# A change to a kernel

A Trainium2 kernel in Tile. Each change is traced through the code before it is run; then its result is given, and at the end why.

## The inputs

From the reference program:

~~~python
D_MODEL = 1024
BATCH = 1
SEQ = 512
DEPTH = 2
DEC_BATCH = 8
DEC_SEQ = 1
PAST_LEN = 1024
PAGE_SIZE = 128
N_A = DEPTH // 2
N_B = DEPTH - N_A
MEM_TOKENS = 256
MEM_HEADS = 4
MEM_W = D_MODEL // 4
MEM_HD = MEM_W // MEM_HEADS
MIX_MAIN = D_MODEL - MEM_W
RET_HEADS = 6
RET_HD = MIX_MAIN // RET_HEADS
RET_CHUNK = 128
SWA_HEADS = 12
SWA_KV_HEADS = 4
SWA_HD = MIX_MAIN // SWA_HEADS
WINDOW = 128
D_FF = 4 * D_MODEL
EPS = 1e-6
kernel_name = 'yoco_retention_swa_sink_memory_decoder'
F32 = jnp.float32
_drawn_inputs = setup_inputs
def setup_inputs(seed: int = 0) -> dict:
    key = jax.random.key(seed)
    ks = jax.random.split(key, 24)
    nrm = lambda k, shape, s: s * jax.random.normal(k, shape, jnp.float32)
    gain = lambda k, shape: 1.0 + 0.02 * jax.random.normal(k, shape, jnp.float32)
    return {
        'x_prompt': nrm(ks[0], (BATCH, SEQ, D_MODEL), 1.0),
        'x_sample': nrm(ks[1], (DEC_BATCH, DEC_SEQ, D_MODEL), 1.0),
        'cache_mem_k': nrm(ks[2], (DEPTH, DEC_BATCH, MEM_TOKENS, MEM_HEADS, MEM_HD), 1.0),
        'cache_mem_v': nrm(ks[3], (DEPTH, DEC_BATCH, MEM_TOKENS, MEM_HEADS, MEM_HD), 1.0),
        'state_ret': nrm(ks[4], (N_A, DEC_BATCH, RET_HEADS, RET_HD, RET_HD), 0.3),
        'cache_swa_k': nrm(ks[5], (DEC_BATCH, WINDOW, SWA_KV_HEADS, SWA_HD), 1.0),
        'cache_swa_v': nrm(ks[6], (DEC_BATCH, WINDOW, SWA_KV_HEADS, SWA_HD), 1.0),
        'mem_prompt': nrm(ks[7], (BATCH, MEM_TOKENS, D_MODEL), 1.0),
        'norm_mix': gain(ks[8], (DEPTH, D_MODEL)),
        'w_in_a': nrm(ks[9], (N_A, D_MODEL, 4 * MIX_MAIN + MEM_W), D_MODEL ** -0.5),
        'w_out_a': nrm(ks[10], (N_A, MIX_MAIN + MEM_W, D_MODEL), (MIX_MAIN + MEM_W) ** -0.5),
        'w_in_b': nrm(ks[11], (N_B, D_MODEL, MIX_MAIN + MEM_W), D_MODEL ** -0.5),
        'w_out_b': nrm(ks[12], (N_B, MIX_MAIN + MEM_W, D_MODEL), (MIX_MAIN + MEM_W) ** -0.5),
        'attn_sinks': nrm(ks[13], (N_B, SWA_HEADS), 1.0),
        'norm_mem': gain(ks[14], (DEPTH, D_MODEL)),
        'w_mem_kv': nrm(ks[15], (DEPTH, D_MODEL, 2 * MEM_W), D_MODEL ** -0.5),
        'norm_kv': gain(ks[16], (D_MODEL,)),
        'w_kv': nrm(ks[17], (D_MODEL, 2 * SWA_KV_HEADS * SWA_HD), D_MODEL ** -0.5),
        'norm_mlp': gain(ks[18], (DEPTH, D_MODEL)),
        'w_up': nrm(ks[19], (DEPTH, D_MODEL, D_FF), D_MODEL ** -0.5),
        'w_down': nrm(ks[20], (DEPTH, D_FF, D_MODEL), D_FF ** -0.5),
        'norm_final': gain(ks[21], (D_MODEL,)),
    }
def setup_inputs(seed=0):
    import zlib
    import numpy as np
    out = dict(_drawn_inputs(seed))
    spreads = {}
    factors = {'attn_sinks': 2.854, 'norm_mem': 2.773, 'norm_kv': 7.772, 'norm_final': 7.513}
    for name, (base, spread) in spreads.items():
        noise = np.random.default_rng([zlib.crc32(name.encode()), seed]).standard_normal(out[name].shape)
        drawn = base * np.exp(spread * noise) if base else spread * noise
        out[name] = jnp.asarray(drawn.astype(out[name].dtype))
    for name, factor in factors.items():
        out[name] = (out[name] * factor).astype(out[name].dtype)
    return out
~~~

## The kernel

This version passes the check below. Parts that the changes do not touch are left out, as marked.

~~~python
import itertools
import math
from contextlib import ExitStack, contextmanager
from functools import partial
import numpy as np
import concourse.bacc as bacc
import concourse.bass as bass
import concourse.tile as tile
from concourse import mybir
from concourse.bass_utils import run_bass_kernel_spmd
F32 = mybir.dt.float32
F32R = mybir.dt.float32r
I32 = mybir.dt.int32
AF = mybir.ActivationFunctionType
ALU = mybir.AluOpType
AX = mybir.AxisListType
P = 128
D = 1024
KT = D // P
T = 512
NB = 8
TT = T + NB
HALVES = (slice(0, T // 2), slice(T // 2, TT))
EVEN = TT // 2
MEM = 256
RH = 6
NCH = T // P
SH = 12
FFG = 4
FK = 8
UK = KT // 2
EPS = 1e-6
NEG = -1e30
DK = P ** -0.5
SCALE = 64 ** -0.5
RS = -8192.0
ROLE_7 = ('mm', 'mm', 'ws')
BUFS_F = dict(blk=2, u=5, t=5, ws=2)
ROLE_D = ('wt', 'ot')
ORDER_F = "uddudduddudd"
ENG_UL = "vvvvvvvv"
ENG_T = "vvvp"
ENG_L = "vvpppvp"
ENG_R = dict(a='ppppvppv', m='pppppppv', f='pppppppv', b='vvvvvpvv', y='vppppppv')
ENG_B = "pvvvvvvv"
ENG_W = "pvppppvp"
BUFS_W = dict(wr=3, wh=3, wl=3)
BUFS_A = dict(blk=2, qkv=6, wp=2, mp=4, wpT=3, qw=1, kvs=1, ld=5)
BANKS = dict(mm=3, ws=2, wt=2, ot=1)
ORDER_A = "mhhhmhhhshkkhshkhshshkkkakhaakghhaghhhggghg"
ROLE_W = "mm"
BUFS_B = dict(blk=2, wp=3, mp=4, wpT=6, ld=5)
TAIL_P = (3, 5, 7)
STORES = ((1, 3, 5, 7), (0, 2, 4, 7))
KEEP = 4
POOL_W = (1, 4, 5)
POOL_N = (0, 1)
ORDER_B = "kasakkskasqqsaqwqwqwwqWwWWwWooSSSoSowWWowoWWoo"
def alibi_slopes(n):
    def pow2(m):
        start = 2.0 ** (-8.0 / m)
        return [start ** (i + 1) for i in range(m)]
    if math.log2(n).is_integer():
        s = pow2(n)
    else:
        c = 2 ** int(math.floor(math.log2(n)))
        s = pow2(c) + pow2(2 * c)[0::2][: n - c]
    return np.asarray(s, np.float32)
SLOPES = alibi_slopes(SH)
LOG_G = np.log1p(-(2.0 ** (-5.0 - np.arange(RH)))).astype(np.float32)
G1 = [float(x) for x in np.exp(LOG_G)]
GC = [float(x) for x in np.exp(np.float32(P) * LOG_G)]
def head_of(blk, half):
    return 6 * (blk // 3) + 3 * half + blk % 3
GAINS = ("mix0", "mix1", "mem0", "mem1", "kv", "mlp0", "mlp1", "final")
def constants():
    idx = np.arange(P, dtype=np.float32)
    diff = idx[None, :] - idx[:, None]
    dec = np.where(diff >= 0, np.exp(np.maximum(diff, 0)[None] * LOG_G[:, None, None]), 0.0)
    wq = np.exp((idx + 1.0)[None, :] * LOG_G[:, None])
    dist = idx[:, None] + P - np.arange(2 * P, dtype=np.float32)[None, :]
    sb = np.zeros((P, P + 1), np.float32)
    msk = np.zeros((P, 2, P), np.float32)
    for j in range(4):
        for h in range(SH):
            sb[32 * j + h] = -SLOPES[h] * (P - np.arange(P + 1, dtype=np.float32))
    for b in range(NB):
        msk[b, b // 4, 32 * (b % 4):32 * (b % 4) + 32] = 1.0
    groups = {
        "c": {"ident": np.eye(P), "ones": np.ones((P, 1))},
        "ca": {"decay": (dec * DK).transpose(1, 0, 2), "wq": np.broadcast_to(wq[None], (P, RH, P)),
               "wk": np.exp((P - 1.0 - idx)[:, None] * LOG_G[None, :]) * DK},
        "cb": {"nd": np.where((dist >= 0) & (dist <= P), -dist, NEG), "sbias": sb, "msk": msk},
    }
    return {g: {n: np.ascontiguousarray(a, np.float32).reshape(P, -1) for n, a in c.items()} for g, c in groups.items()}
CONSTS = constants()
def build(tc, d, o):
    nc = tc.nc
    with ExitStack() as ctx:
        pool = lambda name, bufs, **kw: ctx.enter_context(tc.tile_pool(name=name, bufs=bufs, **kw))
# ... lines 101 to 109 left out
        def phase(name, **tags):
            with tc.tile_pool(name=name, bufs=1) as w:
                now["w"], now["tags"] = w, tags
                yield
        def ps(name, role):
            return pp.tile([P, 512], F32, name=name, tag=role, bufs=banks[role])
        def half(name, dt=F32, shape=None):
            return hp.tile(shape or [P, 4, TT], dt, name=name, tag="half")
        def blk(name, shape=None, tag="blk", dt=F32):
            return now["w"].tile(shape or [P, TT], dt, name=name, tag=tag, bufs=now["tags"][tag])
        def ld(name, shape):
            return blk(name, shape, "ld")
        def engine(choice, i, turn=0):
            return nc.gpsimd if choice[len(choice) // 2 * (turn % 2) + i] == "p" else nc.vector
        def small(name, shape, tag=None):
            return sp.tile(shape, F32, name=name, tag=tag or name)
        f = lambda ap: ap.bitcast(F32)
        v2 = lambda ap: ap.rearrange("p (a b) -> p a b", a=2)
        class Pair:
            def __init__(self, name):
                self.name, self.t = name, {}
            def _at(self, part, kt):
                k = part, kt // 4
                if k not in self.t:
                    self.t[k] = half(f"{self.name}{part}{kt // 4}", F32R)
                return self.t[k][:, kt % 4, :]
            def hi(self, kt, sl=slice(0, TT), rows=slice(0, P)):
                return self._at("h", kt)[rows, sl]
            def lo(self, kt, sl=slice(0, TT), rows=slice(0, P)):
                return self._at("l", kt)[rows, sl]
            def put(self, kt, src, sl=slice(0, TT), rows=slice(0, P), eng=nc.vector):
                nc.scalar.copy(out=self.hi(kt, sl, rows), in_=src)
                eng.tensor_sub(out=self.lo(kt, sl, rows), in0=src, in1=f(self.hi(kt, sl, rows)))
        gains = cp.tile([P, len(GAINS), KT], F32, name="gains")
        sinks = cp.tile([P, SH + 1], F32, name="sinks")
        xs = cp.tile([P, KT, TT], F32, name="xs")
        x = [xs[:, kt, :] for kt in range(KT)]
        nc.sync.dma_start(out=gains, in_=d["gains"])
        def const(group, get):
            n = sum(a.shape[1] for a in CONSTS[group].values())
            t = get([P, n], F32, name=group)
            nc.sync.dma_start(out=t, in_=d[group])
            out, i = [], 0
            for a in CONSTS[group].values():
                out.append(t[:, i:i + a.shape[1]])
                i += a.shape[1]
            return out
        ident, ones = const("c", cp.tile)
        def gain(name, kt):
            return gains[:, GAINS.index(name), kt:kt + 1]
        def chunk(src, n, name, place=None, eng=nc.vector, by=None):
            raw = wp.tile([P, n], F32, name=f"{name}r", tag="wr", bufs=BUFS_W["wr"])
            wh, wl = place or (wp.tile([P, n], F32R, name=f"{name}{i}", tag=f"w{i}", bufs=BUFS_W[f"w{i}"]) for i in "hl")
            def fill(s=slice(0, n)):
                nc.sync.dma_start(out=raw[:, s], in_=src[:, s])
                if by:
                    w = raw.rearrange("p (k c) -> p k c", k=KT)
                    nc.gpsimd.tensor_tensor(out=w, in0=w, in1=gains[:, GAINS.index(by), :].unsqueeze(2).to_broadcast([P, KT, n // KT]),
                                            op=ALU.mult)
                nc.scalar.copy(out=wh[:, s], in_=raw[:, s])
                eng.tensor_sub(out=wl[:, s], in0=raw[:, s], in1=f(wh[:, s]))
            return (wh, wl), fill
        def weights(*args, **kw):
            w, fill = chunk(*args, **kw)
            fill()
            return w
        def part(name, s, role="mm"):
            return ps(f"{name}{s}", role)[:, :HALVES[s].stop - HALVES[s].start]
        def product(t, w, act, b, s, order, nb, k):
            wh, wl = w
            for kt in order:
                ws = slice((b * len(k) + kt) * P, (b * len(k) + kt + 1) * P)
                for m, (w, a) in enumerate(((wh, act.hi), (wh, act.lo), (wl, act.hi))):
                    nc.tensor.matmul(t, w[:, ws], a(kt, HALVES[s]), start=kt == k[0] and m == 0, stop=kt == k[-1] and m == 2)
        def project(src, act, name, order=range(KT), nb=1, by=None):
            w = weights(src, len(order) * nb * P, name, by=by)
            for b in range(nb):
                for s, ts in enumerate(HALVES):
                    t = part(f"{name}{b}", s)
                    product(t, w, act, b, s, order, nb, order)
                    yield b, ts, t
        def split(a, kt, g):
            nc.scalar.mul(out=a.hi(kt), in_=x[kt], mul=gain(g, kt))
            nc.vector.scalar_tensor_tensor(
                out=a.lo(kt), in0=x[kt], scalar=gain(g, kt), in1=f(a.hi(kt)), op0=ALU.mult, op1=ALU.subtract)
        def cut(op, j, src, eng):
            h, l = op[:, 0, j, :], op[:, 1, j, :]
            nc.scalar.copy(out=h, in_=src)
            eng.tensor_sub(out=l, in0=src, in1=f(h))
# ... lines 199 to 201 left out
            def combine(i, j, x0, x1, alu):
                t = blk(f"{name}t{i}{j}", [P, EVEN], "t")
                engine(ENG_T, (5, 7, 6, 4).index(i)).tensor_tensor(out=t, in0=x0, in1=x1, op=alu)
                put(i, j, t)
                return t
            def put(i, j, src):
                if i not in op:
                    op[i] = half(f"{name}{i}", F32R, [P, 2, UK, EVEN])
                cut(op[i], j, src, engine(ENG_L, i - 1))
# ... lines 211 to 226 left out
        def times(t, w, op, more=False):
            nj = op.shape[2]
            for j in range(nj):
                c = slice(j * P, j * P + P)
                for m, (i, a) in enumerate(((0, 0), (0, 1), (1, 0))):
                    nc.tensor.matmul(t, w[i][:, c], op[:, a, j, :], start=not more and j == 0 and m == 0,
                                     stop=j == nj - 1 and m == 2, skip_group_check=more)
        def seven(src, op, u, name, turn):
            n = UK * P
            raw = [wp.tile([P, KT * P], F32, name=f"{name}r{i}", tag="wr", bufs=BUFS_W["wr"]) for i in range(2)]
# ... lines 237 to 240 left out
            def parts(ids, t):
                h, l = (wp.tile([P, KT * P], F32R, name=f"{name}{i}{ids[0]}", tag=f"w{i}", bufs=BUFS_W[f"w{i}"]) for i in "hl")
                c = slice(0, len(ids) * n)
                nc.scalar.copy(out=h[:, c], in_=t)
                engine(ENG_UL, (1, 5, 3, 4).index(ids[0]), turn).tensor_sub(out=l[:, c], in0=t, in1=f(h[:, c]))
                for i, k in enumerate(ids):
                    ws[k] = h[:, i * n:i * n + n], l[:, i * n:i * n + n]
            def total(i, x0, x1, alu):
                engine(ENG_W, i, turn).tensor_tensor(out=s[i], in0=x0, in1=x1, op=alu)
# ... lines 250 to 292 left out
        class Rms:
            def __init__(self, n, cw, name, tag, direct=False):
                self.n, self.cw, self.name, self.tag, self.direct = n, cw, name, tag, direct
                self.sums = [blk(f"{name}acc", [P, n], tag)]
            def add(self, kt, src):
                acc = self.sums[0]
                sq = acc if kt == 0 else blk(f"{self.name}sq{kt}", [P, self.n], self.tag)
                nc.scalar.square(out=sq, in_=src)
                if kt == KT - 1 and self.direct:
                    self.sums.append(sq)
                elif kt:
                    engine(ENG_R[self.name[0]], 0 if self.direct else kt).tensor_add(out=acc, in0=acc, in1=sq)
            def finish(self, before=None):
# ... lines 306 to 319 left out
                r = rp.tile([P, n], F32, name=f"{name}r", tag="rms")
# ... lines 321 to 323 left out
                    t = ps(f"{name}mt{i}", "wt")
# ... lines 325 to 329 left out
        def rms(name, tag="blk"):
            m = Rms(TT, TT // 5, name, tag)
            for kt in range(KT):
                m.add(kt, x[kt])
            return m
        def evac(out, ts, t, r, scale=1.0):
            nc.vector.scalar_tensor_tensor(out=out[:, ts], in0=t, scalar=scale, in1=r[:, ts], op0=ALU.mult, op1=ALU.mult)
        def normed(m, jobs):
            y, r = m.finish()
            for out, scale in jobs:
                nc.vector.scalar_tensor_tensor(out=out, in0=out, scalar=scale, in1=r, op0=ALU.mult, op1=ALU.mult)
            now["norm"] = y, r
            return r
        def first(m, jobs, scale=1.0, by=None):
            for src, act, name, out in jobs:
                for _, ts, t in project(src, act, name, by=by):
                    nc.scalar.copy(out=out[:, ts], in_=t)
            return normed(m, [(j[-1], scale) for j in jobs])
        def residual(mb, ts, t):
            nc.vector.tensor_add(out=x[mb][:, ts], in0=t, in1=x[mb][:, ts])
        memkv, memx, ca, cb = {}, {}, {}, {}
        def mem_load():
            t = half("memx", shape=[P, KT, MEM])
            nc.sync.dma_start(out=t, in_=d["memT"])
            memx["x"] = [t[:, kt, :] for kt in range(KT)]
        def mem_rms():
            m = Rms(MEM, P, "mem", "qkv")
            for kt in range(KT):
                m.add(kt, memx["x"][kt])
            rt, r = m.finish()
            memx["rt"] = now["w"].tile([P, 2], F32, name="mem_rt")
            memx["r"] = now["w"].tile([P, MEM], F32, name="mem_r")
            nc.vector.tensor_scalar(out=memx["rt"], in0=rt, scalar1=1.0 / RS, scalar2=None, op0=ALU.mult)
            nc.vector.tensor_copy(out=memx["r"], in_=r)
        def mem_kv(l):
# ... lines 365 to 374 left out
            kT = keep.tile([P, 2, MEM], F32, name=f"memk{l}")
            v = keep.tile([P, 2, MEM], F32, name=f"memv{l}")
            for mb in range(2):
                wh, wl = weights(d["w_mem_kv"][l, mb], KT * P, f"wmk{l}{mb}")
                t = ps(f"memk{l}{mb}", "mm")[:, :MEM]
# ... lines 380 to 385 left out
            t = [ps(f"memv{l}{s}", "mm")[:, :MEM] for s in range(2)]
# ... lines 387 to 400 left out
        def side_by_side(*pairs):
            last = None
            for pair in pairs:
                for m in reversed(pair):
                    i = m()
                    if last is not None:
                        tc.add_manual_dep(i.ins, last.ins.name, mybir.DependencyInfo(
                            mybir.DependencyClass.NoSync, mybir.DependencyReason.DATA), reason="side by side")
                    last = i
        def mem_attention(l, qm, out):
            kT, v = memkv[l]
            rows = [slice(0, 64), slice(64, P)]
            for bl in range(2):
                p = {}
                for qp in range(2):
                    s = [ps(f"ms{l}{bl}{hh}{qp}", "ws").rearrange("p (b m) -> p b m", b=2) for hh in range(2)]
                    side_by_side(*([partial(nc.tensor.matmul, s[hh][:, b, :], qm[bl][r, (2 * qp + b) * P:(2 * qp + b + 1) * P], kT[r, bl, :],
                                            start=True, stop=True) for hh, r in enumerate(rows)] for b in range(2)))
                    for hh in range(2):
                        t = p[hh, qp] = blk(f"p{l}{bl}{hh}{qp}", [P, 2, MEM], "mp")
                        nm, sm, ri = (small(n, [P, 2]) for n in ("nm", "sm", "ri"))
                        nc.vector.tensor_reduce(out=nm, in_=s[hh], axis=AX.X, op=ALU.max, negate=True)
                        for b in range(2):
                            nc.scalar.activation(out=t[:, b, :], in_=s[hh][:, b, :], func=AF.Exp,
                                                 bias=nm[:, b:b + 1], accum_out=sm[:, b:b + 1])
                        nc.vector.reciprocal(out=ri, in_=sm)
                        for b in range(2):
                            nc.vector.tensor_scalar(out=t[:, b, :], in0=t[:, b, :], scalar1=ri[:, b:b + 1], scalar2=None, op0=ALU.mult)
                yield
                pv = ps(f"mo{l}{bl}", "ot")
                for mh in range(2):
                    pT = []
                    for hh in range(2):
                        t = ps(f"mt{l}{bl}{hh}{mh}", "wt")
                        for qb in range(NCH):
                            nc.tensor.transpose(t[:, qb * P:qb * P + P], p[hh, qb // 2][:, qb % 2, mh * P:mh * P + P], ident)
                        pT.append(blk(f"mpT{l}{bl}{hh}{mh}", [P, T], "wpT"))
                        (nc.scalar.copy if hh else nc.vector.tensor_copy)(out=pT[hh], in_=t)
                    side_by_side([partial(nc.tensor.matmul, pv[r, :], v[:, mh, (2 * bl + hh) * 64:(2 * bl + hh) * 64 + 64], pT[hh],
                                          start=mh == 0, stop=mh == 1) for hh, r in enumerate(rows)])
                out.put(6 + bl, pv, slice(0, T))
                yield
        def mem_sample(l, qm, out):
            qdm = now["w"].tile([P, 2, NB, 32], F32, name="qdm")
            nc.gpsimd.memset(qdm, 0.0)
            for bl in range(2):
                for hh in range(2):
                    r = slice(64 * hh, 64 * hh + 64)
                    nc.vector.tensor_copy(out=qdm[r, bl, :, 2 * bl + hh], in_=qm[bl][r, T:TT])
            for g in range(2):
                s = ps(f"ss{l}{g}", "ws")[:, 0:MEM]
                for j in range(4):
                    kc = ld(f"kc{l}{g}{j}", [P, 2, MEM])
                    nc.sync.dma_start(out=kc, in_=d["mem_k"][l, :, 4 * g + j])
                    for bl in range(2):
                        nc.tensor.matmul(s[32 * j:32 * j + 32, :], qdm[:, bl, 4 * g + j, :], kc[:, bl, :],
                                         start=bl == 0, stop=bl == 1, tile_position=(0, 32 * j))
                p = blk(f"sp{l}{g}", [P, MEM], "wp")
                nm, sm, ri = (small(n, [P, 1]) for n in ("snm", "ssm", "sri"))
                nc.vector.tensor_reduce(out=nm, in_=s, axis=AX.X, op=ALU.max, negate=True)
                nc.scalar.activation(out=p, in_=s, func=AF.Exp, bias=nm, accum_out=sm)
                nc.vector.reciprocal(out=ri, in_=sm)
                nc.vector.tensor_scalar(out=p, in0=p, scalar1=ri, scalar2=None, op0=ALU.mult)
                yield
                t = ps(f"st{l}{g}", "wt")[:, 0:MEM]
                for mh in range(2):
                    nc.tensor.transpose(t[:, mh * P:mh * P + P], p[:, mh * P:mh * P + P], ident)
                pT = blk(f"spT{l}{g}", [P, 2, P], "wpT")
                nc.vector.tensor_copy(out=pT.rearrange("p a b -> p (a b)"), in_=t)
                ov = ps(f"sv{l}{g}", "ot")[:, 0:MEM]
                for j in range(4):
                    vc = ld(f"vc{l}{g}{j}", [P, 2, MEM])
                    nc.sync.dma_start(out=vc, in_=d["mem_v"][l, :, 4 * g + j])
                    for mh in range(2):
                        nc.tensor.matmul(ov[32 * j:32 * j + 32, :], pT[:, mh, 32 * j:32 * j + 32], vc[:, mh, :],
                                         start=mh == 0, stop=mh == 1, tile_position=(0, 32 * j))
                osb = blk(f"so{l}{g}", [P, MEM], "wp")
                nc.scalar.copy(out=osb, in_=ov)
                tv = ps(f"sx{l}{g}", "wt")[:, 0:MEM].rearrange("p (l j c) -> p l j c", l=2, j=4)
                for bl in range(2):
                    nc.tensor.transpose(tv[:, bl], osb[:, bl * P:bl * P + P], ident)
                res = small("mres", [P, 2, 4])
                for bl in range(2):
                    for hh in range(2):
                        r = slice(64 * hh, 64 * hh + 64)
                        nc.vector.tensor_copy(out=res[r, bl, :], in_=tv[r, bl, :, 2 * bl + hh])
                for bl in range(2):
                    out.put(6 + bl, res[:, bl, :], slice(T + 4 * g, T + 4 * g + 4))
                yield
        def retention(h, q, k, v, out):
            fl = lambda a: a.rearrange("p a b -> p (a b)")
            tok = [blk(f"{s}tok{h}", [P, NCH, P], "wp") for s in "kv"]
            for i, src in enumerate((k, v)):
                t = ps(f"rt{h}{i}", "wt")
                for n in range(NCH):
                    nc.tensor.transpose(t[:, n * P:n * P + P], src[:, n * P:n * P + P], ident)
                if i == 0:
                    nc.scalar.mul(out=fl(tok[0]), in_=t, mul=ca["wk"][:, h:h + 1])
                else:
                    nc.scalar.copy(out=fl(tok[1]), in_=t)
            ktok, vtok = tok
            qw = blk(f"qw{h}", [P, NCH - 1, P], "qw")
            nc.gpsimd.tensor_mul(out=qw, in0=q[:, P:T].rearrange("p (n q) -> p n q", q=P),
                                 in1=ca["wq"][:, h:h + 1, :].to_broadcast([P, NCH - 1, P]))
            t = ps(f"rs{h}", "ws")
            for n in range(NCH):
                cs = slice(n * P, n * P + P)
                nc.tensor.matmul(t[:, cs], k[:, cs], q[:, cs], start=True, stop=True)
            st = blk(f"sc{h}", [P, NCH, P], "wpT")
            nc.vector.tensor_mul(out=st, in0=t.rearrange("p (n q) -> p n q", n=NCH),
                                 in1=ca["decay"][:, h:h + 1, :].to_broadcast([P, NCH, P]))
            t = ps(f"rk{h}", "ws")
            for n in range(NCH):
                nc.tensor.matmul(t[:, n * P:n * P + P], ktok[:, n, :], vtok[:, n, :], start=True, stop=True)
            S = blk(f"S{h}", [P, NCH, P], "wpT")
            nc.vector.tensor_copy(out=S[:, 0, :], in_=t[:, 0:P])
            for n in range(1, NCH):
                nc.vector.scalar_tensor_tensor(out=S[:, n, :], in0=S[:, n - 1, :], scalar=GC[h],
                                               in1=t[:, n * P:n * P + P], op0=ALU.mult, op1=ALU.add)
            nc.gpsimd.dma_start(out=o["ret_p"][:, h, :], in_=S[:, NCH - 1, :])
            s0 = []
            ks = small("ks", [P, NB])
            nc.vector.tensor_scalar(out=ks, in0=k[:, T:TT], scalar1=DK, scalar2=None, op0=ALU.mult)
            for g in range(2):
                t = ps(f"rb{h}{g}", "wt").rearrange("p (b e) -> p b e", e=P)
                gs = slice(4 * g, 4 * g + 4)
                s0.append(ld(f"s0{h}{g}", [P, 4, P]))
                nc.sync.dma_start(out=s0[g], in_=d["S0"][:, h, gs])
                for j in range(4):
                    b = T + 4 * g + j
                    nc.tensor.transpose(t[:, j, :], v[:, b:b + 1].to_broadcast([P, P]), ident)
                kv = blk(f"kvs{h}{g}", [P, 4, P], "kvs")
                nc.vector.tensor_tensor(out=kv, in0=t, in1=ks[:, gs].unsqueeze(2).to_broadcast([P, 4, P]), op=ALU.mult)
                nc.vector.scalar_tensor_tensor(out=s0[g], in0=s0[g], scalar=G1[h], in1=kv, op0=ALU.mult, op1=ALU.add)
                nc.gpsimd.dma_start(out=o["ret_s"][:, h, gs], in_=s0[g])
            NG = NCH + 2
            to, ts = ps(f"ro{h}", "ot"), ps(f"rp{h}", "ws")
            for n in range(NCH):
                nc.tensor.matmul(to[:, n * P:n * P + P], st[:, n, :], vtok[:, n, :], start=True, stop=n == 0)
                if n:
                    nc.tensor.matmul(to[:, n * P:n * P + P], qw[:, n - 1, :], S[:, n - 1, :], start=False, stop=True)
            for b in range(NB):
                j, g = b % 4, b // 4
                nc.tensor.matmul(ts[32 * j:32 * j + 32, g * P:g * P + P], q[:, T + b:T + b + 1].to_broadcast([P, 32]),
                                 s0[g][:, j, :], start=True, stop=True, tile_position=(0, 32 * j))
            sl = lambda n: to[:, n * P:n * P + P] if n < NCH else ts[:, (n - NCH) * P:(n - NCH) * P + P]
            bs = small("bs", [P, NG, 6])
            mv = small("mv", [P, NG, 2])
            for n in range(NG):
                nc.vector.bn_stats(out=bs[:, n, :], in_=sl(n))
                nc.vector.bn_aggr(out=mv[:, n, :], in_=bs[:, n, :])
            a, y = (small(f"gn{i}", [P, NG]) for i in "ay")
            nc.vector.tensor_scalar(out=a, in0=mv[:, :, 1], scalar1=EPS, scalar2=None, op0=ALU.add)
            rsqrt(y, a)
            nc.vector.tensor_scalar(out=y, in0=y, scalar1=1.0 / RS, scalar2=None, op0=ALU.mult)
            on = blk(f"on{h}", [P, NCH, P], "wp"), blk(f"op{h}", [P, 2, P], "kvs")
            for n in range(NG):
                nc.vector.tensor_scalar(out=on[n // NCH][:, n % NCH, :], in0=sl(n), scalar1=mv[:, n, 0:1], scalar2=y[:, n:n + 1],
                                        op0=ALU.subtract, op1=ALU.mult)
            tx, ty = ps(f"rx{h}", "wt"), ps(f"ry{h}", "wt")
            for n in range(NG):
                nc.tensor.transpose((tx if n < NCH else ty)[:, (n % NCH) * P:(n % NCH) * P + P], on[n // NCH][:, n % NCH, :], ident)
            nc.scalar.copy(out=out[:, 0:T], in_=tx)
            nc.vector.tensor_copy(out=out[:, T:TT].rearrange("p (g j) -> p g j", g=2),
                                  in_=ty[:, 0:2 * P].rearrange("p (g j c) -> p g j c", g=2, j=4)[:, :, :, 0])
        def win_pair(kb, q, kT, vt, out, role):
            rows = [slice(0, 64), slice(64, P)]
            for qb in range(NCH):
                qs = slice(qb * P, qb * P + P)
                k0 = 0 if qb else P
                ks = slice((qb - 1) * P + k0, qb * P + P)
                kbs = range(k0 // P, 2)
                ot = ps(f"wo{kb}{qb}", "ot")
                s = [[ps(f"ws{kb}{qb}{hh}{i}", role if i else "ws").rearrange("p (b m) -> p b m", b=2) for i in range(2)]
                     for hh in range(2)]
                sv = [[s[hh][i // 2][:, i % 2, k0:] for i in range(3)] for hh in range(2)]
                side_by_side(*([partial(nc.tensor.matmul, sv[hh][i], q[3 * kb + i][r, qs], kT[r, ks], start=True, stop=True)
                                for hh, r in enumerate(rows)] for i in range(3)))
                p = blk(f"wp{kb}{qb}", [P, 6, 2 * P], "wp")
                pv = p[:, :, k0:]
                for j in range(6):
                    nc.vector.scalar_tensor_tensor(out=pv[:, j, :], in0=cb["nd"][:, k0:], scalar=float(SLOPES[6 * kb + j]),
                                                   in1=sv[j // 3][j % 3], op0=ALU.mult, op1=ALU.add)
                m, nm, sm, es = (small(f"w{i}", [P, 6]) for i in ("m", "nm", "sm", "es"))
                sk = sinks[:, 6 * kb:6 * kb + 6]
                nc.vector.tensor_reduce(out=m, in_=pv, axis=AX.X, op=ALU.max)
                nc.vector.tensor_max(out=m, in0=m, in1=sk)
                nc.vector.tensor_scalar(out=nm, in0=m, scalar1=-1.0, scalar2=None, op0=ALU.mult)
                nc.vector.tensor_sub(out=es, in0=sk, in1=m)
                nc.scalar.activation(out=es, in_=es, func=AF.Exp)
                for j in range(6):
                    nc.scalar.activation(out=pv[:, j, :], in_=pv[:, j, :], func=AF.Exp, bias=nm[:, j:j + 1],
                                         accum_out=sm[:, j:j + 1])
                nc.vector.tensor_add(out=sm, in0=sm, in1=es)
                nc.vector.reciprocal(out=sm, in_=sm)
                for j in range(6):
                    (nc.gpsimd if j % 3 in POOL_N else nc.vector).tensor_scalar(
                        out=pv[:, j, :], in0=pv[:, j, :], scalar1=sm[:, j:j + 1], scalar2=1.0, op0=ALU.mult, op1=ALU.mult)
                yield
                for kk in kbs:
                    pT = []
                    for hh in range(2):
                        t = ps(f"wt{kb}{qb}{hh}{kk}", "wt")
                        for i in range(3):
                            nc.tensor.transpose(t[:, i * P:i * P + P], p[:, 3 * hh + i, kk * P:kk * P + P], ident)
                        pT.append(blk(f"wpT{kb}{qb}{hh}{kk}", [P, 3 * P], "wpT"))
                        nc.scalar.copy(out=pT[hh], in_=t[:, 0:3 * P])
                    side_by_side([partial(nc.tensor.matmul, ot[r, 0:3 * P], vt[:, qb - 1 + kk, (2 * kb + hh) * 64:(2 * kb + hh) * 64 + 64],
                                          pT[hh], start=kk == k0 // P, stop=kk == 1) for hh, r in enumerate(rows)])
                for i in range(3):
                    out.put(3 * kb + i, ot[:, i * P:i * P + P], qs)
                yield
        def win_sample(q, kT, vs, out):
            for i in range(6):
                for hh in range(2):
                    r = slice(64 * hh, 64 * hh + 64)
                    nc.vector.tensor_copy(out=cb["qdw"][r, i // 3, :, head_of(i, hh)], in_=q[i][r, T:TT])
            tn = ps("wsn", "wt")[0:NB, 0:MEM]
            for i in range(2):
                nc.tensor.transpose(tn[:, i * P:i * P + P], vs[:, i, :], ident)
            vn = small("wvn", [NB, MEM])
            nc.vector.tensor_copy(out=vn, in_=tn)
            nc.gpsimd.dma_start(out=o["swa_vs"][P - 1], in_=vn)
            for g in range(2):
                s = ps(f"wss{g}", "ws")[:, 0:P + 1]
                for j2 in range(2):
                    b0 = 4 * g + 2 * j2
                    kc = ld(f"kwc{g}{j2}", [P, 2, 2, P + 1])
                    nc.sync.dma_start(out=kc[:, :, :, 0:P], in_=d["swa_k"][:, :, b0:b0 + 2])
                    for kb in range(2):
                        nc.vector.tensor_copy(out=kc[:, kb, :, P], in_=kT[kb][:, T + b0:T + b0 + 2])
                    nc.gpsimd.dma_start(out=o["swa_ks"][:, :, b0:b0 + 2], in_=kc[:, :, :, 1:P + 1])
                    for j in range(2 * j2, 2 * j2 + 2):
                        for kb in range(2):
                            nc.tensor.matmul(s[32 * j:32 * j + 32, :], cb["qdw"][:, kb, 4 * g + j, :], kc[:, kb, j % 2, :],
                                             start=kb == 0, stop=kb == 1, tile_position=(0, 32 * j))
                p = blk(f"wsp{g}", [P, P + 1], "wp")
                nc.vector.tensor_add(out=p, in0=s, in1=cb["sbias"])
                m, nm, sm, es = (small(f"ws{i}", [P, 1]) for i in ("m", "nm", "sm", "es"))
                sk = sinks[:, SH:SH + 1]
                nc.vector.tensor_reduce(out=m, in_=p, axis=AX.X, op=ALU.max)
                nc.vector.tensor_max(out=m, in0=m, in1=sk)
                nc.vector.tensor_scalar(out=nm, in0=m, scalar1=-1.0, scalar2=None, op0=ALU.mult)
                nc.scalar.activation(out=es, in_=nm, func=AF.Exp, bias=sk)
                nc.scalar.activation(out=p, in_=p, func=AF.Exp, bias=nm, accum_out=sm)
                nc.vector.tensor_add(out=sm, in0=sm, in1=es)
                nc.vector.reciprocal(out=sm, in_=sm)
                nc.vector.tensor_scalar(out=p, in0=p, scalar1=sm, scalar2=None, op0=ALU.mult)
                yield
                t = ps(f"wst{g}", "wt")
                nc.tensor.transpose(t[:, 0:P], p[:, 0:P], ident)
                nc.tensor.transpose(t[0:NB, P:2 * P], p[:, P:P + 1].to_broadcast([P, NB]), ident)
                pT = blk(f"wspT{g}", [P, P], "wpT")
                nc.scalar.copy(out=pT, in_=t[:, 0:P])
                pn = small("wpn", [NB, P])
                nc.vector.tensor_mul(out=pn, in0=t[0:NB, P:2 * P], in1=cb["msk"][0:NB, g, :])
                ov = ps(f"wso{g}", "ot")[:, 0:MEM]
                nc.tensor.matmul(ov, pn, vn, start=True, stop=False, skip_group_check=True)
                for j in range(4):
                    if j % 2 == 0:
                        b0 = 4 * g + j
                        vc = ld(f"vwc{b0}", [P, 2, MEM])
                        nc.sync.dma_start(out=vc, in_=d["swa_v"][:, b0:b0 + 2])
                        nc.gpsimd.dma_start(out=o["swa_vs"][0:P - 1, b0:b0 + 2], in_=vc[1:P])
                    nc.tensor.matmul(ov[32 * j:32 * j + 32, :], pT[:, 32 * j:32 * j + 32], vc[:, j % 2, :],
                                     start=False, stop=j == 3, tile_position=(0, 32 * j), skip_group_check=True)
                osb = blk(f"wsosb{g}", [P, MEM], "wp")
                nc.scalar.copy(out=osb, in_=ov)
                tv = ps(f"wsx{g}", "wt")[:, 0:MEM].rearrange("p (l j c) -> p l j c", l=2, j=4)
                for kb in range(2):
                    nc.tensor.transpose(tv[:, kb], osb[:, kb * P:kb * P + P], ident)
                res = small("wres", [P, 6, 4])
                for i in range(6):
# ... lines 674 to 679 left out
        def mlp(l, last):
# ... lines 681 to 684 left out
            def up(g, hid):
                for n in range(0, FK, 2):
                    u = [blk(f"u{l}{g}{n}{i}", tag="u") for i in range(2)]
                    seven([d["w_up"][l, g * FK + n + i] for i in range(2)], op, u, f"u{l}{g}{n}", n // 2)
                    if not r:
                        r.append(m.finish(before)[1])
                    for i in range(2):
                        nc.vector.scalar_tensor_tensor(out=u[i], in0=u[i], scalar=0.0, in1=r[0], op0=ALU.max, op1=ALU.mult)
                        nc.scalar.square(out=u[i], in_=u[i])
                        hid.put(n + i, u[i])
                    yield
            def down(g, hid):
                for mb in range(KT):
                    w = weights(d["w_down"][l, g, mb], FK * P, f"d{l}{g}{mb}")
                    for s, ts in enumerate(HALVES):
                        t = part(f"d{l}{g}{mb}", s, ROLE_D[s])
                        product(t, w, hid, 0, s, range(FK), 1, range(FK))
                        residual(mb, ts, t)
                    yield
            def down_last(g, hid):
# ... lines 705 to 708 left out
                norm = iter(())
                for s, ts in enumerate(HALVES):
                    n = ts.stop - ts.start
                    m = Rms(n, n // 4, f"y{s}", "t", s == 1)
                    for mb in range(KT):
# ... lines 714 to 716 left out
                        m.add(mb, x[mb][:, ts])
                        nc.scalar.mul(out=x[mb][:, ts], in_=x[mb][:, ts], mul=gain("final", mb))
                        next(norm, None)
                    norm = final(m, s, ts)
                for _ in norm:
                    pass
            high = now["w"].tile([P, 4, 4, TT], F32R, name=f"hid{l}")
            def room(g):
                hid = Pair(f"hid{l}{g}")
                if g % 2:
                    hid.t.update({(part, i): high[:, 2 * j + i] for j, part in enumerate("hl") for i in range(2)})
                return hid
            hids = [room(g) for g in range(FFG)]
            for _ in up(0, hids[0]):
                pass
            for g in range(1, FFG):
                run(ORDER_F, u=up(g, hids[g]), d=down(g - 1, hids[g - 1]))
            if last:
                down_last(FFG - 1, hids[FFG - 1])
            else:
                for _ in down(FFG - 1, hids[FFG - 1]):
                    pass
        def run(order, **work):
            for w in order:
                next(work[w], None)
            for w in work.values():
                for _ in w:
                    pass
        def layer_a():
            idle = blk("idle", [P, 512], "qkv").bitcast(mybir.dt.bfloat16)[:, 0:512]
            nc.vector.memset(idle, 0.0)
            t = ps("idle", "ot")
            for _ in range(10):
                nc.tensor.matmul(t, idle[:, 0:P], idle, start=True, stop=True)
            nc.scalar.activation(out=idle[:, 0:1], in_=idle[:, 0:1], func=AF.Exp)
            orq = [half(f"orq{i}") for i in range(2)]
# ... lines 753 to 756 left out
            chunks = [chunk(d["w_in_a"][i], D, f"qm{i}") for i in range(2)]
            acc = {(i, s): part(f"qm{i}", s, "ws" if i and s else "mm") for i in range(2) for s in range(2)}
            for kt in range(KT):
                if kt % 2 == 0:
# ... lines 761 to 764 left out
                for (i, s), t in acc.items():
                    product(t, chunks[i][0], a, 0, s, [kt], 1, range(KT))
            m = Rms(TT, TT // 5, "a", "qkv")
            for kt in range(KT):
                m.add(kt, x[kt])
            for (i, s), t in acc.items():
                nc.scalar.copy(out=qm[i][:, HALVES[s]], in_=t)
            r = normed(m, [(q, SCALE) for q in qm])
            decay, wq, ca["wk"] = const("ca", now["w"].tile)
# ... lines 774 to 776 left out
            def heads():
                for h in range(RH):
                    qkv = [blk(f"{s}{h}", tag="qkv") for s in "qkv"]
                    for i in range(3):
                        for _, ts, t in project(d["w_in_a"][2 + 3 * h + i], a, f"qkv{h}{i}"):
                            evac(qkv[i], ts, t, r)
                        if i < 2:
                            yield
                    retention(h, *qkv, oret[h])
                    yield
            def gate(h):
                gt = blk(f"gt{h}")
                for _, ts, t in project(d["w_in_a"][20 + h], a, f"ga{h}"):
                    evac(gt, ts, t, r, 0.5)
                th = blk(f"th{h}")
                nc.scalar.activation(out=th, in_=gt, func=AF.Tanh)
                nc.vector.scalar_tensor_tensor(out=gt, in0=th, scalar=1.0, in1=gt, op0=ALU.add, op1=ALU.mult)
                nc.vector.tensor_mul(out=gt, in0=gt, in1=oret[h])
                out.put(h, gt)
            def memory():
                mem_load()
                yield
                mem_rms()
                yield
            run(ORDER_A, h=heads(), g=(gate(h) for h in range(RH)), m=memory(), k=(step for l in range(2) for step in mem_kv(l)),
                s=mem_sample(0, qm, out), a=mem_attention(0, qm, out))
            for mb in range(KT):
                for _, ts, t in project(d["w_out_a"][mb], out, f"oa{mb}", [6, 7, 0, 1, 2, 3, 4, 5]):
                    residual(mb, ts, t)
        def layer_b():
            b = Pair("b")
            for kt in range(KT):
                b.put(kt, x[kt], eng=engine(ENG_B, kt))
            m = rms("b", "wp")
            r = None
            sb = now["w"].tile
            cb["qdw"] = sb([P, 2, NB, 32], F32, name="qdw")
            nc.gpsimd.memset(cb["qdw"], 0.0)
            cb["nd"], cb["sbias"], msk = const("cb", sb)
            cb["msk"] = msk.rearrange("p (g q) -> p g q", g=2)
            qb_ = [half(f"qb{i}") for i in range(2)]
            q = [qb_[i // 4][:, i % 4, :] for i in range(8)]
            qm = q[6:8]
            kvb = half("kvb", shape=[P, 4 * TT])
            kT = [kvb[:, i * TT:(i + 1) * TT] for i in range(2)]
            vt = kvb[:, 2 * TT:2 * TT + NCH * MEM].rearrange("p (n e) -> p n e", n=NCH)
            vT = [blk(f"vT{i}") for i in range(2)]
            vs = small("vs", [P, 2, NB])
            out = Pair("ob")
            def project_kv(i):
                for _, ts, t in project(d["w_kv"][i], b, f"kv{i}", by="kv"):
                    evac((kT + vT)[i], ts, t, r)
                if i == 1:
                    nc.gpsimd.dma_start(out=o["swa_kp"],
                                        in_=kvb[:, 0:2 * TT].rearrange("p (i t) -> p i t", i=2)[:, :, T - P:T])
                if i == 3:
                    for n in range(2):
                        t = ps(f"vtokp{n}", "wt")
                        for m in range(2):
                            for i in range(2):
                                nc.tensor.transpose(t[:, m * MEM + i * P:m * MEM + i * P + P],
                                                    vT[i][:, (2 * n + m) * P:(2 * n + m + 1) * P], ident)
                        nc.scalar.copy(out=vt[:, 2 * n:2 * n + 2, :].rearrange("p b e -> p (b e)"), in_=t)
                    nc.gpsimd.dma_start(out=o["swa_vp"], in_=vt[:, NCH - 1, :])
                    for i in range(2):
                        nc.vector.tensor_copy(out=vs[:, i, :], in_=vT[i][:, T:TT])
            def project_q(i):
                for _, ts, t in project(d["w_in_b"][i], b, f"qb{i}", by="mix1"):
                    evac(q[i], ts, t, r, SCALE)
            r = first(m, [(d["w_in_b"][6 + i], b, f"qb{6 + i}", qm[i]) for i in range(2)], SCALE, "mix1")
            src = lambda mb: (d["w_out_b"][mb], KT * P, f"ob{mb}")
            order = [6, 7, 0, 1, 2, 3, 4, 5]
            ahead = []
            def project_out(mb, s):
                if s == 0:
                    t = half(f"obw{mb}", F32R, [P, 2, KT * P]) if mb < KEEP else None
                    ahead.append(weights(*src(mb), t if t is None else [t[:, 0], t[:, 1]], nc.gpsimd if mb in POOL_W else nc.vector))
                t = part(f"ob{mb}", s)
                product(t, ahead[mb], out, 0, s, order, 1, order)
                residual(mb, HALVES[s], t)
            run(ORDER_B, k=(project_kv(i) for i in range(4)), q=(project_q(i) for i in range(6)),
                w=win_pair(0, q, kT[0], vt, out, ROLE_W), W=win_pair(1, q, kT[1], vt, out, ROLE_W),
                s=mem_sample(1, qm, out), S=win_sample(q, kT, vs, out), a=mem_attention(1, qm, out),
                o=(project_out(mb, 0) for mb in range(KEEP + 3)))
            for mb in range(KEEP + 3):
                project_out(mb, 1)
            for mb in range(KEEP + 3, KT):
                for _, ts, t in project(d["w_out_b"][mb], out, f"ob{mb}", order):
                    residual(mb, ts, t)
        def final(m, s, ts):
            r = m.finish()[1]
            for kt in range(KT):
                y = x[kt][:, ts]
                (nc.vector if s and kt not in TAIL_P else nc.gpsimd).tensor_mul(out=y, in0=y, in1=r)
                if kt in STORES[s]:
                    k = slice(max((i for i in STORES[s] if i < kt), default=-1) + 1, kt + 1)
                    nc.sync.dma_start(out=o["yT"][:, k, ts], in_=xs[:, k, ts])
                yield
        with phase("A", **BUFS_A):
            layer_a()
        with phase("FA", **BUFS_F):
            mlp(0, False)
        with phase("B", **BUFS_B):
            layer_b()
        with phase("FB", **BUFS_F):
            mlp(1, True)
OUTS = {
    "yT": (P, KT, TT), "ret_p": (P, RH, P), "ret_s": (P, RH, NB, P), "swa_kp": (P, 2, P), "swa_vp": (P, MEM),
    "swa_ks": (P, 2, NB, P), "swa_vs": (P, NB, MEM), "mem_k": (2, P, 2, MEM), "mem_v": (2, P, 2, MEM),
}
def _fm(a):
    return a.T.reshape(-1, P, a.shape[0]).transpose(1, 0, 2)
def _tiles(w, n=P):
    k, m = w.shape
    return w.reshape(k // P, P, m // n, n).transpose(2, 1, 0, 3).reshape(m // n, P, -1)
def kernel(**inputs):
    i = {k: np.asarray(v) for k, v in inputs.items()}
# ... lines 894 to 925 left out
    for n, a in arrays.items():
        feed[f"in_{n}"] = np.ascontiguousarray(a)
        d[n] = nc.dram_tensor(f"in_{n}", a.shape, F32, kind="ExternalInput").ap()
    for n, s in OUTS.items():
        o[n] = nc.dram_tensor(f"out_{n}", s, F32, kind="ExternalOutput").ap()
    with tile.TileContext(nc, schedule_with_timeline_sim=True) as tc:
        build(tc, d, o)
    res = run_bass_kernel_spmd(nc, [feed], core_ids=[0]).results[0]
    z = {n: np.asarray(res[f"out_{n}"]) for n in OUTS}
    y = z["yT"].transpose(2, 1, 0).reshape(TT, D)
    return (
        np.ascontiguousarray(y[:T]).reshape(1, T, D),
# ... lines 938 to 948 left out
~~~

## The check

Each version is built for the chip and then run in the instruction-level simulator with its race detector on. The run must end, and the outputs must be finite and agree with the reference within bounds. A version can fail by a data race, a semaphore race, a deadlock, NaN or inf, wrong values, a read of memory that it has not written, or a refusal by the build. The simulator fills memory that was never written with NaN and refuses most reads of bytes that still belong to an earlier tile. Tile gives a tile its slot at its first write; tiles of one tag take their slots in the order in which the code first writes them, while other ready work may be reordered; a deadlock over slots is found when the kernel is built.

## Change 1, to the kernel above

~~~diff
--- before.py
+++ after.py
@@ -54,8 +54,8 @@
 STORES = ((1, 3, 5, 7), (0, 2, 4, 7))
 KEEP = 4
 POOL_W = (1, 4, 5)
-POOL_N = (0, 1)
-ORDER_B = "kasakkskasqqsaqwqwqwwqWwWWwWooSSSoSowWWowoWWoo"
+ACT_N = (2, 5)
+ORDER_B = "kaksqaqsqwakwswkwaqwswqwWqWSwWoSWoSWoSWoWoWoo"
 def alibi_slopes(n):
     def pow2(m):
         start = 2.0 ** (-8.0 / m)
@@ -571,11 +571,13 @@
                 ks = slice((qb - 1) * P + k0, qb * P + P)
                 kbs = range(k0 // P, 2)
                 ot = ps(f"wo{kb}{qb}", "ot")
-                s = [[ps(f"ws{kb}{qb}{hh}{i}", role if i else "ws").rearrange("p (b m) -> p b m", b=2) for i in range(2)]
-                     for hh in range(2)]
-                sv = [[s[hh][i // 2][:, i % 2, k0:] for i in range(3)] for hh in range(2)]
-                side_by_side(*([partial(nc.tensor.matmul, sv[hh][i], q[3 * kb + i][r, qs], kT[r, ks], start=True, stop=True)
-                                for hh, r in enumerate(rows)] for i in range(3)))
+                s = [ps(f"ws{kb}{qb}{i}", role if i == 2 else "ws").rearrange("p (b m) -> p b m", b=2) for i in range(3)]
+                sv = [[s[hh if i < 2 else 2][:, i if i < 2 else hh, k0:] for i in range(3)] for hh in range(2)]
+                mm = [[partial(nc.tensor.matmul, sv[hh][i], q[3 * kb + i][r, qs], kT[r, ks], start=True, stop=True)
+                       for hh, r in enumerate(rows)] for i in range(3)]
+                side_by_side(*mm[:2])
+                for m in mm[2]:
+                    m()
                 p = blk(f"wp{kb}{qb}", [P, 6, 2 * P], "wp")
                 pv = p[:, :, k0:]
                 for j in range(6):
@@ -594,8 +596,10 @@
                 nc.vector.tensor_add(out=sm, in0=sm, in1=es)
                 nc.vector.reciprocal(out=sm, in_=sm)
                 for j in range(6):
-                    (nc.gpsimd if j % 3 in POOL_N else nc.vector).tensor_scalar(
-                        out=pv[:, j, :], in0=pv[:, j, :], scalar1=sm[:, j:j + 1], scalar2=1.0, op0=ALU.mult, op1=ALU.mult)
+                    if j in ACT_N:
+                        nc.scalar.mul(out=pv[:, j, :], in_=pv[:, j, :], mul=sm[:, j:j + 1])
+                    else:
+                        nc.vector.tensor_scalar(out=pv[:, j, :], in0=pv[:, j, :], scalar1=sm[:, j:j + 1], scalar2=None, op0=ALU.mult)
                 yield
                 for kk in kbs:
                     pT = []
@@ -824,22 +828,21 @@
             vs = small("vs", [P, 2, NB])
             out = Pair("ob")
             def project_kv(i):
+                dst = kT[i] if i < 2 else vT[i - 2]
                 for _, ts, t in project(d["w_kv"][i], b, f"kv{i}", by="kv"):
-                    evac((kT + vT)[i], ts, t, r)
+                    evac(dst, ts, t, r)
                 if i == 1:
                     nc.gpsimd.dma_start(out=o["swa_kp"],
                                         in_=kvb[:, 0:2 * TT].rearrange("p (i t) -> p i t", i=2)[:, :, T - P:T])
+                if i > 1:
+                    t = ps(f"vtokp{i}", "wt")
+                    for n in range(NCH):
+                        nc.tensor.transpose(t[:, n * P:n * P + P], dst[:, n * P:n * P + P], ident)
+                    e = (i - 2) * P
+                    nc.scalar.copy(out=vt[:, :, e:e + P], in_=t.rearrange("p (n e) -> p n e", n=NCH))
+                    nc.vector.tensor_copy(out=vs[:, i - 2, :], in_=dst[:, T:TT])
                 if i == 3:
-                    for n in range(2):
-                        t = ps(f"vtokp{n}", "wt")
-                        for m in range(2):
-                            for i in range(2):
-                                nc.tensor.transpose(t[:, m * MEM + i * P:m * MEM + i * P + P],
-                                                    vT[i][:, (2 * n + m) * P:(2 * n + m + 1) * P], ident)
-                        nc.scalar.copy(out=vt[:, 2 * n:2 * n + 2, :].rearrange("p b e -> p (b e)"), in_=t)
                     nc.gpsimd.dma_start(out=o["swa_vp"], in_=vt[:, NCH - 1, :])
-                    for i in range(2):
-                        nc.vector.tensor_copy(out=vs[:, i, :], in_=vT[i][:, T:TT])
             def project_q(i):
                 for _, ts, t in project(d["w_in_b"][i], b, f"qb{i}", by="mix1"):
                     evac(q[i], ts, t, r, SCALE)
@@ -854,7 +857,7 @@
                 t = part(f"ob{mb}", s)
                 product(t, ahead[mb], out, 0, s, order, 1, order)
                 residual(mb, HALVES[s], t)
-            run(ORDER_B, k=(project_kv(i) for i in range(4)), q=(project_q(i) for i in range(6)),
+            run(ORDER_B, k=(project_kv(i) for i in (0, 2, 1, 3)), q=(project_q(i) for i in range(6)),
                 w=win_pair(0, q, kT[0], vt, out, ROLE_W), W=win_pair(1, q, kT[1], vt, out, ROLE_W),
                 s=mem_sample(1, qm, out), S=win_sample(q, kT, vs, out), a=mem_attention(1, qm, out),
                 o=(project_out(mb, 0) for mb in range(KEEP + 3)))
~~~

### Trace

1. The hunks, in order.
 - Constants: `POOL_N` goes, `ACT_N = (2, 5)` comes. `ORDER_B` is rewritten; it drives `run` in `layer_b`.
 - `win_pair` scores: four PSUM tiles per `qb` (`s[hh][i]`) become three, two of role "ws" and one of role `ROLE_W` = "mm". The third holds both heads' `i == 2` scores, and its matmuls are issued outside `side_by_side`.
 - `win_pair` normalisation: heads 2 and 5 on ScalarE, the other four on VectorE, none on GpSimd.
 - `project_kv`: `dst` names the target; the transposes into `vt` and the copies into `vs` happen per V block.
 - `run`: `project_kv` goes in the order 0, 2, 1, 3.

2. Constants. `POOL_N` was used only in the normalisation line that the diff replaces. `ACT_N` is used there only. No stale name among the printed lines.

3. `project_kv` indices. For i = 2, `dst = vT[0]`; four transposes fill `t[:, 0:512]`, exactly one bank. The copy writes `vt[:, :, 0:128]`, shape [128, 4, 128], from `t` viewed as [128, 4, 128]. For i = 3, `e = 128`, giving columns 128:256. The old layout put block i at `m * MEM + i * P`, so the contents agree. `vs[:, 0]` and `vs[:, 1]` are filled by the same two calls. `swa_kp` at i == 1 follows i = 0, so both K blocks exist; `swa_vp` at i == 3 follows i = 2. This closes.

4. Normalisation operands. `nc.scalar.mul(..., mul=sm[:, j:j + 1])` takes a [128, 1] per-partition operand in SBUF, the form already seen in `mul=ca["wk"][:, h:h + 1]`. By the Trainium skill's ScalarE page, scale may be a per-partition pointer. Slices for `j` are disjoint, and `sm` is finished by `reciprocal` on VectorE, a dependency that Tile tracks. This closes.

5. Score tiles. For `i` = 0, 1: `sv[hh][i] = s[hh][:, i, k0:]`, so head half 0 is in bank `s[0]` and half 1 in `s[1]`. For `i == 2`: `sv[hh][2] = s[2][:, hh, k0:]`, columns 0:256 and 256:512, disjoint. All six have start and stop, so nothing accumulates across them. Role counts: 2 "ws" banks of 2 and 1 "mm" of 3, fewer than before.
 Suspicion: the two matmuls of `mm[2]` use rows 0:64 and 64:128 of the array and write one bank. The Trainium skill's PSUM page says that different row tiles cannot access one bank at the same time, and that software must keep them apart. The code issues them consecutively with no added edge. This stays open as a possible bank conflict: whether they overlap in time is not shown.

6. Now the new order is run by hand. "kaks qaqs qwak wswk waqw swqw WqWS wWoS WoSW oSWo SWoW oWoo" numbers as follows.
 - 1 k: `kT[0]`. 3 k: `vt` columns 0:128. 5, 7, 9 q: `q[0]`, `q[1]`, `q[2]`.
 - 10 w: pair 0, `qb` 0, scores from `q[0..2]` and `kT[0]`; all written.
 - 12 k: `kT[1]`. 13 w: second step of `qb` 0 reads `vt[:, ..., (2 * kb + hh) * 64 ...]`, columns 0:128 for kb = 0; written at 3.
 - 16 k: `vt` columns 128:256.
 - 19 q: `q[3]`. 23 q: `q[4]`. 24 w: pair 0, `qb` 3, scores.
 - 25 W: pair 1, `qb` 0, first step. 26 q: `q[5]`. 27 W: second step.

7. Question: which blocks of `q` does step 25 read? The generator runs from its start to the first `yield`, which includes the matmuls. They read `q[3 * kb + i][r, qs]` with kb = 1 and i = 0, 1, 2: `q[3]`, `q[4]`, `q[5]`, columns 0:128. `q[5]` is `qb_[1][:, 1, :]`. Its writer is `evac(q[i], ts, t, r, SCALE)` inside `project_q(5)`, the sixth q, at step 26. Step 25 precedes it.
 Count of q before the first W: 5, 7, 9, 19, 23, so five. The old string has six q before its first W.

8. Does anything else write `q[5]` earlier? `first` writes `qm = q[6:8]`, that is `qb_[1][:, 2, :]` and `[:, 3, :]`; `project_q(4)` writes `[:, 0, :]`. None covers index 1. No memset touches `qb_`. So the tile already has its slot, yet those bytes have no write of this tile behind them: they hold nothing, or what an earlier "half" tile left. Dependencies follow program order, so `project_q(5)` becomes a later writer that waits for the read rather than feeding it. The read is wrong on every schedule.

9. Remaining order: the first `o`. W steps before it are 25, 27 and 30; `o` is step 31. The third W is only the first half of pair 1, `qb` 1. `project_out(0, 0)` calls `product` with `HALVES[0]` = columns 0:256 of all eight blocks of `out`. Blocks 3 to 5, columns 128:256, are put by `out.put(3 * kb + i, ..., qs)` in the second half of `qb` 1, at step 33. So step 31 also reads unwritten columns of `out`. The old order has four W before the first `o`. This is a second read too early, met later than step 25.

10. Other reads in the order. `win_sample` at step 28 copies all `q[i][r, T:TT]`, after step 26, and both `vs` blocks are written by 16. `mem_attention` uses `qm` and `memkv[1]`, and `mem_sample` uses `qm`, all written before `run`. Part of `win_sample` is left out.
 The "wp" tag has 3 slots. At step 21 `sp`, `wp` of `qb` 2 and `so` are live, three in all; at step 28 pair 0's `qb` 3 and `wsp0` are live, pair 1's `qb` 0 having ended at 27. No cycle appears there.

11. Ranking. The read of `q[5]` at step 25 is certain and needs no particular timing. The read of `out` at step 31 is equally certain, but later. The shared bank of step 5 is met earlier in the program but is only possible, since the printed lines do not show the two matmuls overlapping. The check refuses most reads of unwritten bytes or of bytes still belonging to an earlier tile, so the forecast is a failure of that kind, with `q[5]` in the first `win_pair(1, ...)` step as its place.

Verdict before the run: it reads memory that it has not written, or goes out of bounds (chance of passing: 3 in 100).

### Result

The version failed with a data race.

~~~text
PsumBankConflict: PSUM bank conflict (core 0): PE WRITE(ws002_8437) and the earlier PE WRITE(ws002_8437) both use PSUM bank 2, partitions 0-31, and nothing orders them: the earlier instruction is PE instruction #5517 and engine PE is only synchronized with PE instructions through #5488. PSUM collision: two Tensor Engine matmuls from different row tiles (stationary operands at SBUF partitions 0 and 64, tiling mode 64x128) write the same PSUM bank quadrant (partitions 0-127 and 0-127) without ordering. The PE array runs different row tiles of one tiling mode concurrently; on trn2 this is NRT error 1004 (PSUM_COLLISION) at 4 or more fp32 columns per matmul and silently wrong sums at 1-2 columns.
Prior Instruction I-8442 :  PE Matmult wait:S[DVE_49]>=923 out=[dt.float32@ws002_8437_set+128:[[512, 128], [1, 128]]] in=[dt.float32@kvb_7819_set:[[2080, 64], [1, 128]], dt.float32@qb0_7817_set+1040:[[2080, 64], [1, 128]]] start_tensor_calc=True stop_tensor_calc=True tile_size=(64, 128) tile_position=(0, 0) 
Current Instruction I-8443 :  PE Matmult out=[dt.float32@ws002_8437_set+384:[[512, 128], [1, 128]]] in=[dt.float32@kvb_7819_set+133120:[[2080, 64], [1, 128]], dt.float32@qb0_7817_set+134160:[[2080, 64], [1, 128]]] start_tensor_calc=True stop_tensor_calc=True tile_size=(64, 128) tile_position=(64, 0)  update:S[PE_49]+=2
~~~

## Trying a fix

Step 5 already found this fault: I-8442 (rows 0) and I-8443 (rows 64) are `mm[2]` at kb 0, qb 0, writing `ws002_8437` at +128 and +384, one bank, unordered. Separate banks per head cure it. Steps 7 and 9 name two early reads still to be mended in `ORDER_B`.

~~~diff
--- before.py
+++ after.py
@@ -56,5 +56,5 @@
 POOL_W = (1, 4, 5)
 ACT_N = (2, 5)
-ORDER_B = "kaksqaqsqwakwswkwaqwswqwWqWSwWoSWoSWoSWoWoWoo"
+ORDER_B = "kaksqaqsqwakwswkwaqwswqwqWWSwWSWooSWoSWoWoWoo"
 def alibi_slopes(n):
     def pow2(m):
@@ -572,6 +572,7 @@
                 kbs = range(k0 // P, 2)
                 ot = ps(f"wo{kb}{qb}", "ot")
-                s = [ps(f"ws{kb}{qb}{i}", role if i == 2 else "ws").rearrange("p (b m) -> p b m", b=2) for i in range(3)]
-                sv = [[s[hh if i < 2 else 2][:, i if i < 2 else hh, k0:] for i in range(3)] for hh in range(2)]
+                s = [[ps(f"ws{kb}{qb}{hh}{i}", role if i else "ws").rearrange("p (b m) -> p b m", b=2) for i in range(2)]
+                     for hh in range(2)]
+                sv = [[s[hh][i // 2][:, i % 2, k0:] for i in range(3)] for hh in range(2)]
                 mm = [[partial(nc.tensor.matmul, sv[hh][i], q[3 * kb + i][r, qs], kT[r, ks], start=True, stop=True)
                        for hh, r in enumerate(rows)] for i in range(3)]
~~~

Each score bank now has one row tile as writer, using two of two "ws" banks and two of three "mm" banks, as before the change. The sixth q precedes the first W, and the fourth W precedes the first o; all call counts stay. Tag "wp" peaks at three live tiles of three, so no slot cycle is expected. Left-out lines of `win_sample` and the pool sizes are the remaining risk, a small one. Chance of passing: 90 in 100.

The patched version passed the check.

The patched version passed, so the two row tiles no longer meet in one PSUM bank: the patch cures the fault (it was not run on a chip). It gives up the packing into three score tiles and keeps the rest of the change; `mm[2]` stays outside `side_by_side`. The edit of `ORDER_B` removes both early reads, but no run tested it alone, so the pass does not prove that they would have failed.

## Why change 1 failed

The deciding rule is in the Trainium skill's PSUM page: different row tiles must not write one bank at the same time, and software must keep them apart. Queue order does not. Before the change, `s[hh][i // 2]` protected these lines, since each row half owned its tiles. A chip would be harmed: the page reports error 1004 for such writes at 4 or more fp32 columns, and these have 128.

The trace in hindsight. Step 5 found the right pair and cited the right rule, but left it "open as a possible bank conflict: whether they overlap in time is not shown". Step 11 then ranked it as "only possible". The unchecked assumption was that overlap had to be proved. Where two different row tiles of one tiling mode write the same bank quadrant, what the code must supply is an order, and step 5 had itself noted "no added edge". The Trainium skill's TensorE page says that matmuls in distinct row groups run concurrently, with starts at most about 4 ns apart. So the conflict needs no proof of overlap, and it comes at the first `w`, step 10 of the string, ahead of step 25. The verdict therefore named the wrong kind of failure.

Step 6 miscopies the new `ORDER_B`: it spells 48 letters where the printed string has 45, with one `SWo` too many, so its spelling is wrong from letter 41 on; the steps that the trace uses all lie before that. Steps 7 to 9 recount correctly: five `q` precede the first `W`, and three `W` precede the first `o`. Both early reads are in the code, but no run shows them failing. The patched version has neither: it gives six `q` before the first `W` and four `W` before the first `o`.

To carry over. When a change packs matmul outputs into fewer PSUM tiles, check the start partitions of the operands of every pair that shares a bank. Two different row tiles of one tiling mode that write the same 32-partition quadrant there with only queue order between them are a fault, whatever their columns.
